# A change to a kernel

A Trainium2 kernel in raw Bass. Each change is traced through the code before it is run; then its result is given, and at the end why.

## The inputs

From the reference program:

~~~python
D_MODEL = 1024
BATCH = 1
SEQ = 512
DEPTH = 1
CHUNK = 64
Q_BLOCK = 128
MLA_HEADS = 8
MLA_NOPE = 64
MLA_ROPE = 32
MLA_V = 64
MLA_Q_RANK = 384
MLA_KV_RANK = 256
ROPE_THETA = 10000.0
RWKV_HEADS = 8
RWKV_HEAD = 64
RWKV_WIDTH = RWKV_HEADS * RWKV_HEAD
DECAY_RANK = 64
AAA_RANK = 64
GATE_RANK = 128
GN_EPS = 64e-5
N_GROUPS = 4
EXPERTS_PER_GROUP = 8
N_EXPERTS = N_GROUPS * EXPERTS_PER_GROUP
TOP_K_IN_GROUP = 2
EXPERT_FF = 256
RMS_EPS = 1e-6
N_BRANCHES = 2
NEG_INF = -1e30
MLA_IN = MLA_Q_RANK + MLA_KV_RANK + MLA_ROPE
RWKV_IN = 3 * RWKV_WIDTH + DECAY_RANK + AAA_RANK + GATE_RANK
GATE_IN = N_BRANCHES * D_MODEL
IN_WIDTH = MLA_IN + RWKV_IN + GATE_IN
IN_SPLITS = (MLA_Q_RANK, MLA_Q_RANK + MLA_KV_RANK, MLA_IN, MLA_IN + RWKV_IN)
RWKV_SPLITS = (RWKV_WIDTH, 2 * RWKV_WIDTH, 3 * RWKV_WIDTH, 3 * RWKV_WIDTH + DECAY_RANK, 3 * RWKV_WIDTH + DECAY_RANK + AAA_RANK)
kernel_name = 'hybrid_mla_rwkv7_hmoe_block'
~~~

The reference program's inputs, by name, type and shape:

~~~text
x: float32 [1, 512, 1024]
c: float32 [1, 1024]
positions: int32 [1, 512]
w_ada: float32 [1, 1024, 6144]
b_ada: float32 [1, 6144]
g_pre_mix: float32 [1, 1024]
g_post_mix: float32 [1, 1024]
g_pre_ffn: float32 [1, 1024]
g_post_ffn: float32 [1, 1024]
w_in: float32 [1, 1024, 4512]
g_cq: float32 [1, 384]
w_uq: float32 [1, 384, 768]
g_ckv: float32 [1, 256]
w_ukv: float32 [1, 256, 1024]
w_o_mla: float32 [1, 512, 1024]
mu_shift: float32 [1, 1792]
w_decay_up: float32 [1, 64, 512]
decay_bias: float32 [1, 512]
w_a_up: float32 [1, 64, 512]
a_bias: float32 [1, 512]
w_g_up: float32 [1, 128, 512]
k_k: float32 [1, 512]
k_a: float32 [1, 512]
r_k: float32 [1, 8, 64]
lnx_w: float32 [1, 512]
lnx_b: float32 [1, 512]
w_o_rwkv: float32 [1, 512, 1024]
w_out: float32 [1, 1024, 1024]
w_router_group: float32 [1, 1024, 4]
b_router_group: float32 [1, 4]
w_router_expert: float32 [1, 1024, 32]
b_router_expert: float32 [1, 32]
w_exp_gate: float32 [1, 32, 1024, 256]
w_exp_up: float32 [1, 32, 1024, 256]
w_exp_down: float32 [1, 32, 256, 1024]
~~~

## The kernel

This version passes the check below. Parts that the changes do not touch are left out, as marked.

~~~python
import math
from contextlib import ExitStack
import numpy as np
import concourse.bass as bass
from concourse import mybir
F32 = mybir.dt.float32
I32 = mybir.dt.int32
ALU = mybir.AluOpType
ACT = mybir.ActivationFunctionType
AX = mybir.AxisListType
P = 128
S = 512
D = 1024
NT = S // P
ND = D // P
HEADS = 8
NOPE, ROPE, VD = 64, 32, 64
QR, KVR = 384, 256
RW = 512
NJ = RW // P
ZR = 3 * RW + 64 + 64 + 128
NZ = ZR // P
C_CKV, C_KR, C_ZR = QR, QR + KVR, QR + KVR + ROPE
C_GATE = C_ZR + ZR
NE, NG, EG, FF = 32, 4, 8, 256
ATT_SCALE = 1.0 / math.sqrt(NOPE + ROPE)
RMS_EPS, GN_EPS = 1e-6, 64e-5
DECAY = -math.exp(-0.5)
CH = 128
NC = S // CH
LEVELS = 7
NEG = -1e30
ROPE_THETA = 10000.0
ROUND = 1.5 * 2.0 ** 23
TWO_PI = 2 * math.pi
ROWS = {}
# ... lines 37 to 42 left out
NROWS = _at
def two_pi_parts():
    def short(x, bits):
        m, e = math.frexp(x)
        return math.ldexp(round(m * 2 ** bits) / 2 ** bits, e)
    a = short(TWO_PI, 11)
    b = short(TWO_PI - a, 11)
    return a, b, float(np.float32(TWO_PI - a - b))
def job_list():
    jobs = ["par", "ada0", "ada1", "ada2", "ada3"]
# ... lines 53 to 89 left out
    for hf in range(2):
# ... lines 91 to 94 left out
    jobs += [f"lg{i}" for i in range(NT)]
    return jobs
def layer(nc, I, out):
    JOBS = {n: i for i, n in enumerate(job_list())}
    TP1, TP2, TP3 = two_pi_parts()
    with ExitStack() as ctx:
        arena = ctx.enter_context(nc.sbuf_tensor("arena", [P, 206 * 256], F32))
        ps = ctx.enter_context(nc.psum_tensor("ps", [P, 8, 512], F32))
        def at(kb, *shape):
            n = 1
            for s in shape:
                n *= s
            v = arena[:, int(kb * 256):int(kb * 256) + n]
            if len(shape) == 1:
                return v
            names = [chr(97 + i) for i in range(len(shape))]
            return v.rearrange(f"p ({' '.join(names)}) -> p {' '.join(names)}", **dict(zip(names, shape)))
        sems = {}
        def sem(name):
            if name not in sems:
                sems[name] = ctx.enter_context(nc.semaphore(name))
            return sems[name]
        psum_full = [sem(f"psum_full{b}") for b in range(8)]
        psum_free = [sem(f"psum_free{b}") for b in range(8)]
        SLOT, NSLOT = 16, 3
        HT = at(48, ND, S)
        X = at(64, NT, D)
        SQ = at(64, 5, S)
        Q, K, V = at(64, HEADS, S), at(80, HEADS, S), at(96, NT, RW)
        CQ, CKV, KR, KRS = at(104, 3, S), at(110, 2, S), at(114, S), at(116, S)
        OT = at(118, NJ, S)
        ZS = at(126, NZ, S)
        RAW = at(154, 4, S + 1)
        PROWS = at(104, P)
        IDXP, IDXF, IDXX = (at(k, P).bitcast(I32) for k in (104.5, 105, 105.5))
        POSI = at(106, S).bitcast(I32)
        ACC = at(163, 2, S)
        TR = at(167, 5, S)
        SWK = at(180, 8, 32)
        COS, SIN = at(181, S), at(183, S)
        PR, PT = at(163, 3, S), at(169, 2, NT, S)
        AR = at(64, NJ, NC, 2, CH)
        CUM = KT = at(80, NJ, S)
        RESET = BT = at(88, NJ, S)
        G, SW, AA = at(96, NJ, S), at(104, NJ, S), at(154, NJ, S)
        T1, KK = at(163, NJ, S), at(171, NJ, S)
        RZ, KZ, VZ = ZS[:, 0:4], ZS[:, 4:8], ZS[:, 8:12]
        XI, XT, SA = at(104, HEADS, CH), at(108, HEADS, CH), at(112, HEADS, VD)
        BTOK, KTOK, VTOK, ST = at(114, RW), at(116, RW), at(150, RW), at(152, NJ, VD)
        TOK = [BTOK, KTOK, VTOK]
        MOFF = at(154, 2, HEADS, CH)
        MR, NR = at(163, HEADS, 2 * CH), at(171, HEADS, 2 * CH)
        P1, RHS = at(179, HEADS, CH), at(183, HEADS, VD)
        BONUS, YT = RZ, KZ
        GA, GB, MIX = at(163, 4, S), at(171, 4, S), at(80, ND, S)
        XN2, YACC, JUNK = at(126, NT, D), at(142, NT, D), at(104, D)
        ACTT, SIL, TUP = at(80, 2, 2, S), at(88, 2, 2, S), at(108, S)
        IDENT, XU, MASKS, MASK2 = at(185, P), at(185.5, P), at(186, LEVELS, P), at(189.5, 2, P)
        BO, BOM, ONES, PAR = at(190.5, P), at(191, P), at(191.5, P), at(192, P)
        GROW = at(192.5, 2, D)
        COLS = at(200.5, 160)
        MODA1, MODB1, MODA2, MODB2 = (COLS[:, 8 * i:8 * i + 8] for i in range(4))
        OMKA, SS2, RS2, SIGN = COLS[:, 32:36], COLS[:, 36:40], COLS[:, 40:44], COLS[:, 44:45]
        SSY, SS4 = COLS[:, 48:56], COLS[:, 56:60]
        SILC, SS, RSTD = COLS[:, 64:72], COLS[:, 72:76], COLS[:, 76:80]
        RSUM, RINV = COLS[:, 96:128], COLS[:, 128:160]
        WR = at(201.25, ND, 36)
        MX, NMX = at(202.5, 32), at(202.75, 32)
        MID, FDEC = at(203, NJ, NC), at(203.25, NJ, NC)
        COMB = at(203.5, NT, NE)
        BR = at(204, 36)
        LOGITS = at(163, NT, 36)
        GHOT, GEXP = at(164, NT, NG), at(164.25, NT, NG)
        EIN, ETMP, HOT1, HOT2 = (at(164.5 + 0.25 * k, NT, EG) for k in range(4))
        GMX, PSEL, EMX1, EMX2, E21, W1, TMX, DUM = (at(165.5 + 0.0625 * k, NT) for k in range(8))
        RANKW, CB = at(166, 8), at(166.25, 2, NT)
        EW = [(at(24 * s, ND, FF), at(24 * s + 8, ND, FF), at(24 * s + 16, 2, D)) for s in range(2)]
        def par(v, j=None):
            a, k = ROWS[v]
            return PAR[:, a:a + k] if j is None else PAR[:, a + j:a + j + 1]
        def wsrc(w, c0, n, k=ND):
            return w[:, c0:c0 + n].rearrange("(k p) n -> p k n", p=P)
        W = {n: I[n][0] for n in ("w_ada", "w_in", "w_uq", "w_ukv", "w_o_mla", "w_o_rwkv", "w_out")}
# ... lines 178 to 187 left out
        for hf in range(2):
# ... lines 189 to 193 left out
        SEQ = {n: i for i, (n, _, _) in enumerate(items)}
        NPARTS = {"uq": 12, "ukv": 4, "ups": 3, "oo0": 2, "oo1": 2}
# ... lines 196 to 204 left out
        def wbuf(name, *shape):
            return at(SLOT * (SEQ[name] % NSLOT), *shape)
        def wait_weights(eng, name):
            i = SEQ[name]
            eng.wait_ge(sem(f"w_landed{i % NSLOT}"), landed[i])
        def full(eng, job):
            n = JOBS[job]
            eng.wait_ge(psum_full[n % 8], n // 8 + 1)
        def bank_of(job):
            return JOBS[job] % 8
        def bank(job):
            return ps[:, JOBS[job] % 8, :]
        block = ctx.enter_context(nc.Block())
        LAST_JOB = {"cq": "cq2", "kv": "krs", "r": "z3", "k": "z7", "vv": "z11", "wag": "z13", "uq": "qn3",
                    "ukv": "v3", "ups": "ug3", "ga0": "ga0_3", "ga1": "ga1_3", "gb0": "gb0_3", "gb1": "gb1_3",
                    "oo0": "or0_3", "oo1": "or1_3", "wo0": "yo3_0", "wo1": "yo3_1"}
        UNITS = [(h, q) for h in range(HEADS) for q in range(NT)]
        BASE = [sum(1 for n in JOBS.values() if n % 8 == b) for b in range(8)]
        N0 = len(JOBS)
        def MOE_SEQ(n):
            return sum(1 for m in range(N0, n) if m % 8 == n % 8)
        def drained(eng, job):
            n = JOBS[job]
            eng.wait_ge(psum_free[n % 8], n // 8 + 1)
        def flat(name):
            v = I[name]
            return v.rearrange("a h c -> a (h c)") if len(v.shape) == 3 else v
        @block.sync
        def _(sp):
            for name, (a, k) in ROWS.items():
                sp.dma_start(PROWS[a:a + k, :], flat(name).rearrange("a (k p) -> (a k) p", p=P)).then_inc(sem("rows_landed"), 16)
            sp.dma_start(POSI, I["positions"].partition_broadcast(P).rearrange("p a s -> p (a s)")).then_inc(sem("pos_landed"), 16)
            sp.dma_start(X, I["x"][0].rearrange("(i p) d -> p i d", p=P)).then_inc(sem("x_landed"), 16)
            for i, (name, who, src) in enumerate(items):
                if i >= NSLOT:
# ... lines 240 to 258 left out
                elif name == "ukv":
                    u, w4 = wbuf(name, 2, 2, 512), src.rearrange("p k (h c) -> p k h c", h=HEADS)
                    for k in range(2):
                        for n in range(2):
                            sp.dma_start(u[:, k, n, :].rearrange("p (h c) -> p h c", h=HEADS),
                                         w4[:, k, :, 64 * n:64 * n + 64]).then_inc(landed_sem, 16)
                elif name[:2] == "oo":
                    u = wbuf(name, 2, 4, 512)
                    for n in range(2):
                        sp.dma_start(u[:, n], src[n]).then_inc(landed_sem, 16)
                else:
                    sp.dma_start(wbuf(name, src.shape[1], src.shape[2]), src).then_inc(landed_sem, 16)
                if name == "ada3":
                    sp.dma_start(GROW[:, 0, :], I["g_post_mix"].partition_broadcast(P).rearrange("p a s -> p (a s)")).then_inc(sem("grow_landed"), 16)
                    sp.dma_start(GROW[:, 1, :], I["g_post_ffn"].partition_broadcast(P).rearrange("p a s -> p (a s)")).then_inc(sem("grow_landed"), 16)
                    sp.dma_start(WR[:, :, 0:NG], wsrc(I["w_router_group"][0], 0, NG)).then_inc(sem("wr_landed"), 16)
                    sp.dma_start(WR[:, :, NG:], wsrc(I["w_router_expert"][0], 0, NE)).then_inc(sem("wr_landed"), 16)
                    sp.dma_start(BR[0:1, 0:NG], I["b_router_group"]).then_inc(sem("wr_landed"), 16)
                    sp.dma_start(BR[0:1, NG:], I["b_router_expert"]).then_inc(sem("wr_landed"), 16)
            full(sp, f"y{NC - 1}_1")
            sp.dma_start(X, I["x"][0].rearrange("(i p) d -> p i d", p=P)).then_inc(sem("x_landed"), 16)
            full(sp, "yo3_1")
            with sp.Fori(0, NE // 2) as i:
                for s in range(2):
                    last = N0 + 12 * s + 11
                    sp.wait_ge(psum_full[last % 8], BASE[last % 8] + 3 * i + MOE_SEQ(last) - 2)
                    e = i * 2 + s
                    ew = sem(f"expert_landed{s}")
                    sp.dma_start(EW[s][0], I["w_exp_gate"][0, bass.ds(e, 1)].rearrange("a (k p) n -> p (a k) n", p=P)).then_inc(ew, 16)
                    sp.dma_start(EW[s][1], I["w_exp_up"][0, bass.ds(e, 1)].rearrange("a (k p) n -> p (a k) n", p=P)).then_inc(ew, 16)
                    sp.dma_start(EW[s][2], I["w_exp_down"][0, bass.ds(e, 1)].rearrange("a (k p) n -> p (a k) n", p=P)).then_inc(ew, 16)
            for i in range(NT):
                sp.wait_ge(sem("out_ready"), i + 1)
                sp.dma_start(out[0, i * P:(i + 1) * P, :], X[:, i, :]).then_inc(sem("out_stored"), 16)
            sp.wait_ge(sem("out_stored"), 16 * NT)
        @block.gpsimd
        def _(pool):
            step = [0]
            def link(ins):
                step[0] += 1
                ins.then_inc(sem("pool_step"), 1)
                pool.wait_ge(sem("pool_step"), step[0])
            nc.gpsimd.iota(IDXP, [[0, P]], base=0, channel_multiplier=1).then_inc(sem("iota"), 1)
            pool.wait_ge(sem("iota"), 1)
            nc.gpsimd.iota(IDXF, [[1, P]], base=0, channel_multiplier=0).then_inc(sem("iota"), 1)
            pool.wait_ge(sem("iota"), 2)
            nc.gpsimd.memset(ONES, 1.0).then_inc(sem("ones"), 1)
            pool.wait_ge(sem("ones"), 1)
            link(nc.gpsimd.memset(RAW[:, :, 0:1], 0.0))
            wait_weights(pool, "kv")
            kv = wbuf("kv", ND, 288)
            link(nc.gpsimd.tensor_copy(SWK[:, :, 0:16], kv[:, :, 272:288]))
            nc.gpsimd.tensor_copy(SWK[:, :, 16:32], kv[:, :, 256:272]).then_inc(sem("swk"), 1)
            pool.wait_ge(sem("swk"), 1)
            full(pool, "z0")
            link(nc.gpsimd.memset(Q[96:100], 1.0))
            link(nc.gpsimd.affine_select(out=Q[96:100], in_=Q[96:100], compare_op=ALU.is_ge, fill=0.0, base=0,
                                        pattern=[[0, HEADS], [1, S]], channel_multiplier=-P))
            link(nc.gpsimd.affine_select(out=Q[96:100], in_=Q[96:100], compare_op=ALU.is_ge, fill=0.0, base=63,
                                        pattern=[[0, HEADS], [-1, S]], channel_multiplier=P))
            link(nc.gpsimd.memset(K[96:100], NEG))
            link(nc.gpsimd.affine_select(out=K[96:100], in_=K[96:100], compare_op=ALU.is_ge, fill=0.0, base=-64,
                                        pattern=[[0, HEADS], [1, S]], channel_multiplier=-P))
            nc.gpsimd.affine_select(out=K[96:100], in_=K[96:100], compare_op=ALU.is_ge, fill=0.0, base=127, pattern=[[0, HEADS], [-1, S]], channel_multiplier=P).then_inc(sem("chunk_mask"), 1)
            pool.wait_ge(sem("chunk_mask"), 1)
            pool.wait_ge(sem("k_rope0"), 1)
            nc.gpsimd.tensor_copy(K[64:96, 1:HEADS, :], K[64:96, 0:1, :].to_broadcast([32, HEADS - 1, S])).then_inc(sem("k_rope"), 1)
            pool.wait_ge(sem("k_rope"), 1)
            for c in range(NC):
                if c > 0:
                    full(pool, f"sa{c - 1}")
                for g in range(2):
                    drained(pool, f"mr{c}_{g}_0")
                    drained(pool, f"mr{c}_{g}_1")
                    mt = MR[:, 4 * g:4 * g + 4, 0:CH]
                    xt = XT[:, 4 * g:4 * g + 4, :]
                    link(nc.gpsimd.tensor_tensor(xt, mt, MASKS[:, 0:1, :].to_broadcast([P, 4, CH]), ALU.mult))
                    nc.gpsimd.tensor_tensor(xt, xt, IDENT.unsqueeze(1).to_broadcast([P, 4, CH]), ALU.add).then_inc(sem("xt_start"), 1)
                    pool.wait_ge(sem("xt_start"), 2 * c + g + 1)
                for l in range(1, LEVELS):
                    for g in range(2):
                        if l > 2:
                            full(pool, f"p{c}_{l - 2}_{g}")
                        nc.gpsimd.tensor_tensor(MOFF[:, l % 2, 4 * g:4 * g + 4, :], MR[:, 4 * g:4 * g + 4, 0:CH], MASKS[:, l:l + 1, :].to_broadcast([P, 4, CH]), ALU.mult).then_inc(sem("moff"), 1)
                        pool.wait_ge(sem("moff"), 2 * ((LEVELS - 1) * c + l - 1) + g + 1)
        @block.tensor
        def _(pe):
            T = nc.tensor
            state = {"n": 0}
            def fill(job):
                n = JOBS[job]
                assert n == state["n"], (job, n, state["n"])
                state["n"] += 1
                if n >= 8:
                    pe.wait_ge(psum_free[n % 8], n // 8)
                return ps[:, n % 8, :]
            def project(job, lhs, rhs, n_k, o=None):
                b = fill(job)
                o = b if o is None else o(b)
                for k in range(n_k):
                    mm = T.matmul(o, lhs(k), rhs(k), start=(k == 0), stop=(k == n_k - 1))
                mm.then_inc(psum_full[bank_of(job)], 1)
# ... lines 361 to 374 left out
            pe.wait_ge(sem("rows_landed"), 16 * len(ROWS))
# ... lines 376 to 502 left out
                def stage(job, g, lhs, rhs):
                    b = fill(job)
                    for j in range(4):
                        mm = T.matmul(b[:, j * P:(j + 1) * P], lhs[:, 4 * g + j, :], rhs[:, 4 * g + j, :], start=True, stop=True)
                    mm.then_inc(psum_full[bank_of(job)], 1)
                for l in range(1, LEVELS):
                    for g in range(2):
                        pe.wait_ge(sem("moff"), 2 * ((LEVELS - 1) * c + l - 1) + g + 1)
# ... lines 511 to 593 left out
            for i in range(NT):
                for n in range(2):
                    w = wbuf(f"wo{n}", ND, 512)
                    project(f"yo{i}_{n}", lambda k: MIX[:, k, i * P:(i + 1) * P], lambda k: w[:, k, :], ND)
            pe.wait_ge(sem("xn2"), 4)
            for j in range(ND):
                b = fill(f"hT{j}")
                for i in range(NT):
                    mm = T.transpose(b[:, i * P:(i + 1) * P], XN2[:, i, j * P:(j + 1) * P], IDENT)
                mm.then_inc(psum_full[bank_of(f"hT{j}")], 1)
            for j in range(ND):
                drained(pe, f"hT{j}")
            pe.wait_ge(sem("wr_landed"), 64)
            for i in range(NT):
# ... lines 608 to 610 left out
                mm = T.matmul(b[:, 0:36], ONES[0:1, :], BR[0:1, :], start=False, stop=True)
                mm.then_inc(psum_full[bank_of(f"lg{i}")], 1)
            with pe.Fori(0, NE // 2) as it:
                for s in range(2):
                    pe.wait_ge(sem(f"expert_landed{s}"), 48 * it + 48)
                    for m in range(12):
                        n = N0 + 12 * s + m
                        pe.wait_ge(psum_free[n % 8], BASE[n % 8] + 3 * it + MOE_SEQ(n))
                        b = ps[:, n % 8, :]
                        if m < 4:
                            w, t = EW[s][m // 2], m % 2
                            for k in range(ND):
                                mm = T.matmul(b, w[:, k, t * P:(t + 1) * P], HT[:, k, :], start=(k == 0), stop=(k == ND - 1))
                        else:
                            i, hf = (m - 4) // 2, (m - 4) % 2
                            if m == 4:
                                pe.wait_ge(sem("act_ready"), 4 * it + 2 * s + 2)
                            for k in range(2):
                                mm = T.matmul(b, ACTT[:, s, k, i * P:(i + 1) * P], EW[s][2][:, k, hf * 512:(hf + 1) * 512],
                                              start=(k == 0), stop=(k == 1))
                        mm.then_inc(psum_full[n % 8], 1)
        @block.scalar
        def _(act):
            step = [0]
            def link(ins):
                step[0] += 1
                ins.then_inc(sem("act_step"), 1)
                act.wait_ge(sem("act_step"), step[0])
            A = nc.scalar.activation
            for i in range(NT):
                if i == 0:
                    act.wait_ge(sem("x_landed"), 16)
                link(A(K[:, 0:2, :].rearrange("p a s -> p (a s)"), X[:, i, :], ACT.Square, accum_out=SS[:, i:i + 1]))
            nc.scalar.copy(SS[:, 0:4], SS[:, 0:4]).then_inc(sem("x_ss"), 1)
            act.wait_ge(sem("x_ss"), 1)
            act.wait_ge(sem("x_var"), 1)
# ... lines 647 to 805 left out
            for j in range(1, ND, 2):
                full(act, f"hT{j}")
                A(HT[:, j, :], bank(f"hT{j}"), ACT.Identity, bias=MODB2[:, j:j + 1], scale=MODA2[:, j:j + 1]).then_inc(psum_free[bank_of(f"hT{j}")], 1)
                drained(act, f"hT{j}")
            act.wait_ge(sem("gmax"), 1)
            A(GEXP, GEXP, ACT.Exp).then_inc(sem("gexp"), 1)
            act.wait_ge(sem("gexp"), 1)
            act.wait_ge(sem("emax"), 1)
            A(E21, E21, ACT.Exp).then_inc(sem("eexp"), 1)
            act.wait_ge(sem("eexp"), 1)
            with act.Fori(0, NE // 2) as it:
                for s in range(2):
                    for m in range(2):
                        n = N0 + 12 * s + m
                        act.wait_ge(psum_full[n % 8], BASE[n % 8] + 3 * it + MOE_SEQ(n) + 1)
                        A(SIL[:, s, m, :], ps[:, n % 8, :], ACT.Silu).then_inc(psum_free[n % 8], 1)
            act.wait_ge(sem("y_fin"), 1)
            for i in range(NT):
                link(A(JUNK, YACC[:, i, :], ACT.Square, accum_out=SS[:, i:i + 1]))
            nc.scalar.copy(SS, SS).then_inc(sem("fin_ss"), 1)
            act.wait_ge(sem("fin_ss"), 1)
            act.wait_ge(sem("fin_var"), 1)
            A(SS, SS, ACT.Sqrt).then_inc(sem("fin_sqrt"), 1)
            act.wait_ge(sem("fin_sqrt"), 1)
        @block.vector
        def _(dve):
            step = [0]
            def link(ins):
                step[0] += 1
                ins.then_inc(sem("dve_step"), 1)
                dve.wait_ge(sem("dve_step"), step[0])
            v = nc.vector
            dve.wait_ge(sem("iota"), 2)
            link(v.tensor_tensor(IDXX, IDXP, IDXF, ALU.bitwise_xor))
            link(v.tensor_copy(XU, IDXX))
# ... lines 841 to 1161 left out
                v.tensor_scalar(XN2[:, i, :], X[:, i, :], RS2[:, i:i + 1], None, ALU.mult).then_inc(sem("xn2"), 1)
                dve.wait_ge(sem("xn2"), i + 1)
# ... lines 1164 to 1195 left out
            first_max(ETMP, EG, EMX2, HOT2)
            v.tensor_tensor(E21, EMX2, EMX1, ALU.subtract).then_inc(sem("emax"), 1)
            dve.wait_ge(sem("emax"), 1)
            dve.wait_ge(sem("eexp"), 1)
# ... lines 1200 to 1203 left out
            link(v.tensor_tensor(HOT1, HOT1, W1.unsqueeze(2).to_broadcast([P, NT, EG]), ALU.mult))
            link(v.tensor_tensor(HOT2, HOT2, E21.unsqueeze(2).to_broadcast([P, NT, EG]), ALU.mult))
            link(v.tensor_tensor(HOT1, HOT1, HOT2, ALU.add))
            for g in range(NG):
                link(v.tensor_tensor(COMB[:, :, g * EG:(g + 1) * EG], HOT1, GHOT[:, :, g:g + 1].to_broadcast([P, NT, EG]), ALU.mult))
            link(v.memset(YACC, 0.0))
            with dve.Fori(0, NE // 2) as it:
                for s in range(2):
                    cb = CB[:, s]
                    v.tensor_copy(cb, COMB[:, :, bass.ds(it * 2 + s, 1)].rearrange("p i o -> p (i o)")).then_inc(sem("comb_step"), 1)
                    for m in range(2, 12):
                        n = N0 + 12 * s + m
                        dve.wait_ge(psum_full[n % 8], BASE[n % 8] + 3 * it + MOE_SEQ(n) + 1)
                        b = ps[:, n % 8, :]
                        if m < 4:
                            g = n - 2
                            dve.wait_ge(psum_free[g % 8], BASE[g % 8] + 3 * it + MOE_SEQ(g) + 1)
                            v.tensor_tensor(ACTT[:, s, m - 2, :], b, SIL[:, s, m - 2, :], ALU.mult).then_inc(sem("act_ready"), 1)
                            dve.wait_ge(sem("act_ready"), 4 * it + 2 * s + m - 1)
                            v.tensor_copy(DUM, DUM).then_inc(psum_free[n % 8], 1)
                        else:
                            i, hf = (m - 4) // 2, (m - 4) % 2
                            y = YACC[:, i, hf * 512:(hf + 1) * 512]
                            if m == 4:
                                dve.wait_ge(sem("comb_step"), 2 * it + s + 1)
                            v.scalar_tensor_tensor(y, b, cb[:, i:i + 1], y, ALU.mult, ALU.add).then_inc(psum_free[n % 8], 1)
            v.tensor_copy(DUM, DUM).then_inc(sem("y_fin"), 1)
            dve.wait_ge(sem("y_fin"), 1)
            dve.wait_ge(sem("fin_ss"), 1)
            v.tensor_scalar(SS, SS, 1.0 / D, RMS_EPS, ALU.mult, ALU.add).then_inc(sem("fin_var"), 1)
            dve.wait_ge(sem("fin_var"), 1)
            dve.wait_ge(sem("fin_sqrt"), 1)
            link(v.reciprocal(SS, SS))
            for i in range(NT):
                link(v.scalar_tensor_tensor(YACC[:, i, :], YACC[:, i, :], SS[:, i:i + 1], GROW[:, 1, :], ALU.mult, ALU.mult))
                v.tensor_tensor(X[:, i, :], X[:, i, :], YACC[:, i, :], ALU.add).then_inc(sem("out_ready"), 1)
                dve.wait_ge(sem("out_ready"), i + 1)
_INS = ['x', 'c', 'positions', 'w_ada', 'b_ada', 'g_pre_mix', 'g_post_mix', 'g_pre_ffn', 'g_post_ffn',
        'w_in', 'g_cq', 'w_uq', 'g_ckv', 'w_ukv', 'w_o_mla', 'mu_shift', 'w_decay_up', 'decay_bias',
# ... lines 1243 to 1245 left out
def kernel(**inputs):
# ... lines 1247 to 1252 left out
    for name in _INS:
        a = _np.ascontiguousarray(inputs[name])
        arrays[f"in_{name}"] = a
        aps[name] = nc.dram_tensor(f"in_{name}", a.shape, _mybir.dt.from_np(a.dtype), kind="ExternalInput").ap()
    freq = _np.tile((ROPE_THETA ** (-_np.arange(0, ROPE, 2) / ROPE)).astype(_np.float32), 128 // (ROPE // 2))[None, :]
    arrays["rope_inv_freq"] = freq
    aps["inv_freq"] = nc.dram_tensor("rope_inv_freq", freq.shape, _mybir.dt.float32, kind="ExternalInput").ap()
    out = nc.dram_tensor("out_0", (1, S, D), _mybir.dt.float32, kind="ExternalOutput").ap()
# ... lines 1261 to 1264 left out
~~~

## The check

Each version is built for the chip and then run in the instruction-level simulator with its race detector on. The run must end, and the outputs must be finite and agree with the reference within bounds. A version can fail by a data race, a semaphore race, a deadlock, NaN or inf, wrong values, a read of memory that it has not written, or a refusal by the build. The simulator fills memory that was never written with NaN and refuses most reads of bytes that still belong to an earlier tile.

## Change 1, to the kernel above

~~~diff
--- before.py
+++ after.py
@@ -5,6 +5,7 @@
 from concourse import mybir
 F32 = mybir.dt.float32
 I32 = mybir.dt.int32
+U32 = mybir.dt.uint32
 ALU = mybir.AluOpType
 ACT = mybir.ActivationFunctionType
 AX = mybir.AxisListType
@@ -29,6 +30,10 @@
 CH = 128
 NC = S // CH
 LEVELS = 7
+CAP = 128
+XBLK = (2 * S - 1) // CAP
+NBLK = NE + XBLK
+FAR = 1 << 20
 NEG = -1e30
 ROPE_THETA = 10000.0
 ROUND = 1.5 * 2.0 ** 23
@@ -92,13 +97,16 @@
             jobs += [f"{k}{hf}_{j}" for j in range(4)]
     jobs += [f"yo{i}_{n}" for i in range(NT) for n in range(2)]
     jobs += [f"hT{j}" for j in range(ND)]
-    jobs += [f"lg{i}" for i in range(NT)]
+    jobs += [f"lg{i}" for i in range(NT)] + ["rank"]
     return jobs
 def layer(nc, I, out):
     JOBS = {n: i for i, n in enumerate(job_list())}
     TP1, TP2, TP3 = two_pi_parts()
     with ExitStack() as ctx:
         arena = ctx.enter_context(nc.sbuf_tensor("arena", [P, 206 * 256], F32))
+        XD = nc.dram_tensor("normed_tokens", [S, D], F32).ap()
+        YD = nc.dram_tensor("expert_rows", [2 * S, D], F32).ap()
+        TABD = nc.dram_tensor("block_table", [P * NBLK, 4], I32).ap()
         ps = ctx.enter_context(nc.psum_tensor("ps", [P, 8, 512], F32))
         def at(kb, *shape):
             n = 1
@@ -147,8 +155,13 @@
         P1, RHS = at(179, HEADS, CH), at(183, HEADS, VD)
         BONUS, YT = RZ, KZ
         GA, GB, MIX = at(163, 4, S), at(171, 4, S), at(80, ND, S)
-        XN2, YACC, JUNK = at(126, NT, D), at(142, NT, D), at(104, D)
-        ACTT, SIL, TUP = at(80, 2, 2, S), at(88, 2, 2, S), at(108, S)
+        XN2, YS, JUNK = at(126, NT, D), at(126, NT, D), at(104, D)
+        TUP = at(108, S)
+        XG, HG, YB = at(48, 3, D), at(104, 3, ND, P), at(142, 3, D)
+        SIL, ACTB, ACTT = at(154, 3, FF), at(157, 3, FF), at(160, 3, 2, P)
+        EW = [(at(k, ND, 2, FF), at(k + 16, 2, D)) for k in (0, 24, 80)]
+        GU_BANK = (2, 3, 7)
+        YL = at(0, NT, 2, D)
         IDENT, XU, MASKS, MASK2 = at(185, P), at(185.5, P), at(186, LEVELS, P), at(189.5, 2, P)
         BO, BOM, ONES, PAR = at(190.5, P), at(191, P), at(191.5, P), at(192, P)
         GROW = at(192.5, 2, D)
@@ -167,8 +180,19 @@
         GHOT, GEXP = at(164, NT, NG), at(164.25, NT, NG)
         EIN, ETMP, HOT1, HOT2 = (at(164.5 + 0.25 * k, NT, EG) for k in range(4))
         GMX, PSEL, EMX1, EMX2, E21, W1, TMX, DUM = (at(165.5 + 0.0625 * k, NT) for k in range(8))
-        RANKW, CB = at(166, 8), at(166.25, 2, NT)
-        EW = [(at(24 * s, ND, FF), at(24 * s + 8, ND, FF), at(24 * s + 16, 2, D)) for s in range(2)]
+        RANKW = at(166, 8)
+        SEL = at(170, 3, NT, NE)
+        RANK, CNT = at(171.5, NT, NE), at(172, NE)
+        EXTRA, INCL, EIDX, STMP = at(172.25, NE), at(172.5, NE), at(172.75, NE), at(173, NT, NE)
+        RK, EK, XK, QK, QT = (at(173.5 + 0.03125 * k, NT) for k in range(5))
+        OVT, OVS, BIDX = at(174, XBLK, NE), at(182, XBLK), at(182.25, XBLK)
+        OVE, OVN = at(182.5, XBLK).bitcast(I32), at(182.75, 1).bitcast(I32)
+        TOK4, EIDI, BIDI = at(183, NT).bitcast(I32), at(183.25, NE).bitcast(I32), at(183.5, XBLK).bitcast(I32)
+        REC = at(184, 2, NT, 4).bitcast(I32)
+        ROWI = at(184.25, 2, NT).bitcast(I32)
+        GI, SR = at(184.375, 3, 4).bitcast(I32), at(184.5, 3, 4).bitcast(I32)
+        TAB = at(166.25, NBLK, 4).bitcast(I32)
+        DEFT = at(179, NBLK, 4).bitcast(I32)
         def par(v, j=None):
             a, k = ROWS[v]
             return PAR[:, a:a + k] if j is None else PAR[:, a + j:a + j + 1]
@@ -220,9 +244,6 @@
                     "oo0": "or0_3", "oo1": "or1_3", "wo0": "yo3_0", "wo1": "yo3_1"}
         UNITS = [(h, q) for h in range(HEADS) for q in range(NT)]
         BASE = [sum(1 for n in JOBS.values() if n % 8 == b) for b in range(8)]
-        N0 = len(JOBS)
-        def MOE_SEQ(n):
-            return sum(1 for m in range(N0, n) if m % 8 == n % 8)
         def drained(eng, job):
             n = JOBS[job]
             eng.wait_ge(psum_free[n % 8], n // 8 + 1)
@@ -277,16 +298,39 @@
                     sp.dma_start(BR[0:1, NG:], I["b_router_expert"]).then_inc(sem("wr_landed"), 16)
             full(sp, f"y{NC - 1}_1")
             sp.dma_start(X, I["x"][0].rearrange("(i p) d -> p i d", p=P)).then_inc(sem("x_landed"), 16)
+            def load_expert(e, s, landed_sem):
+                g, d = EW[s]
+                for n, w in enumerate(("w_exp_gate", "w_exp_up")):
+                    sp.dma_start(g[:, :, n, :], I[w][0, bass.ds(e, 1)].rearrange("a (k p) n -> p (a k) n", p=P)).then_inc(sem(landed_sem), 16)
+                sp.dma_start(d, I["w_exp_down"][0, bass.ds(e, 1)].rearrange("a (k p) n -> p (a k) n", p=P)).then_inc(sem(landed_sem), 16)
             full(sp, "yo3_1")
-            with sp.Fori(0, NE // 2) as i:
-                for s in range(2):
-                    last = N0 + 12 * s + 11
-                    sp.wait_ge(psum_full[last % 8], BASE[last % 8] + 3 * i + MOE_SEQ(last) - 2)
-                    e = i * 2 + s
-                    ew = sem(f"expert_landed{s}")
-                    sp.dma_start(EW[s][0], I["w_exp_gate"][0, bass.ds(e, 1)].rearrange("a (k p) n -> p (a k) n", p=P)).then_inc(ew, 16)
-                    sp.dma_start(EW[s][1], I["w_exp_up"][0, bass.ds(e, 1)].rearrange("a (k p) n -> p (a k) n", p=P)).then_inc(ew, 16)
-                    sp.dma_start(EW[s][2], I["w_exp_down"][0, bass.ds(e, 1)].rearrange("a (k p) n -> p (a k) n", p=P)).then_inc(ew, 16)
+            for b in range(3):
+                load_expert(b, b, f"expert_landed{b}")
+            sp.wait_ge(sem("table_default"), 1)
+            sp.dma_start(TABD.rearrange("(p b) c -> p b c", p=P), DEFT).then_inc(sem("table_cleared"), 16)
+            for i in range(NT):
+                sp.wait_ge(sem("xn2"), i + 1)
+                sp.dma_start(XD[i * P:(i + 1) * P, :], XN2[:, i, :]).then_inc(sem("xn_stored"), 16)
+            sp.wait_ge(sem("table_filled"), 16 * 2 * NT)
+            sp.dma_start(TAB, TABD.rearrange("(p b) c -> p b c", p=P)).then_inc(sem("table_landed"), 16)
+            with sp.Fori(0, 9) as i:
+                for j in range(3):
+                    b = i * 3 + 3 + j
+                    sp.wait_ge(sem("dn_full"), b * 2 - 4)
+                    load_expert(b, j, f"expert_landed{j}")
+            for b in (30, 31):
+                sp.wait_ge(sem("dn_full"), 2 * b - 4)
+                load_expert(b, b % 3, f"expert_landed{b % 3}")
+            sp.wait_ge(sem("overflow_known"), 1)
+            more = sp.value_load(OVN[0:1, 0:1], min_val=0, max_val=XBLK)
+            with sp.If(more > 0):
+                with sp.Fori(0, XBLK) as i:
+                    sp.wait_ge(sem("dn_full"), i * 2 + 2 * NE)
+                    e = sp.value_load(OVE[0:1, bass.ds(i, 1)], min_val=0, max_val=NE - 1)
+                    load_expert(e, 0, "more_expert_landed")
+            sp.wait_ge(sem("rows_stored"), 1)
+            for i in range(NT):
+                sp.dma_start(YL[:, i, :, :], YD[2 * P * i:2 * P * (i + 1), :].rearrange("(p c) d -> p c d", c=2)).then_inc(sem(f"rows_landed{i}"), 16)
             for i in range(NT):
                 sp.wait_ge(sem("out_ready"), i + 1)
                 sp.dma_start(out[0, i * P:(i + 1) * P, :], X[:, i, :]).then_inc(sem("out_stored"), 16)
@@ -341,6 +385,69 @@
                             full(pool, f"p{c}_{l - 2}_{g}")
                         nc.gpsimd.tensor_tensor(MOFF[:, l % 2, 4 * g:4 * g + 4, :], MR[:, 4 * g:4 * g + 4, 0:CH], MASKS[:, l:l + 1, :].to_broadcast([P, 4, CH]), ALU.mult).then_inc(sem("moff"), 1)
                         pool.wait_ge(sem("moff"), 2 * ((LEVELS - 1) * c + l - 1) + g + 1)
+            nc.gpsimd.iota(TOK4, [[P, NT]], base=0, channel_multiplier=1).then_inc(sem("route_iota"), 1)
+            nc.gpsimd.iota(EIDI, [[1, NE]], base=0, channel_multiplier=0).then_inc(sem("route_iota"), 1)
+            nc.gpsimd.iota(BIDI, [[1, XBLK]], base=0, channel_multiplier=0).then_inc(sem("route_iota"), 1)
+            full(pool, "hT0")
+            nc.gpsimd.iota(DEFT, [[4, NBLK], [1, 4]], base=FAR, channel_multiplier=4 * NBLK).then_inc(sem("table_default"), 1)
+            for i in range(NT):
+                full(pool, f"lg{i}")
+            link(nc.gpsimd.memset(XG, 0.0))
+            pool.wait_ge(sem("records"), 1)
+            pool.wait_ge(sem("table_cleared"), 16)
+            for k in range(2):
+                for i in range(NT):
+                    nc.gpsimd.indirect_dma_start(TABD, bass.IndirectOffsetOnAxis(ap=ROWI[:, k, i:i + 1].bitcast(U32), axis=0),
+                                                 REC[:, k, i, :], None).then_inc(sem("table_filled"), 16)
+            pool.wait_ge(sem("table_landed"), 16)
+            pool.wait_ge(sem("xn_stored"), 16 * NT)
+            def gather(b, s, landed_sem):
+                link_to(nc.gpsimd.tensor_copy(GI[:, s, :], TAB[:, bass.ds(b, 1), :].rearrange("p a c -> p (a c)")), "gi", b)
+                nc.gpsimd.indirect_dma_start(XG[:, s, :], None, XD, bass.IndirectOffsetOnAxis(ap=GI[:, s, 0:1].bitcast(U32), axis=0),
+                                             bounds_check=S - 1, oob_is_err=False).then_inc(sem(landed_sem), 16)
+            def record(b, s):
+                link_to(nc.gpsimd.tensor_copy(SR[:, s, :], TAB[:, bass.ds(b, 1), :].rearrange("p a c -> p (a c)")), "sr_ready", b)
+            def link_to(ins, name, b):
+                ins.then_inc(sem(name), 1)
+                pool.wait_ge(sem(name), b + 1)
+            def scatter(b, s, stored_sem):
+                for n in range(2):
+                    pool.wait_ge(sem(f"dn_free{n}"), b + 1)
+                nc.gpsimd.indirect_dma_start(YD, bass.IndirectOffsetOnAxis(ap=SR[:, s, 1:2].bitcast(U32), axis=0), YB[:, s, :], None,
+                                             bounds_check=2 * S - 1, oob_is_err=False).then_inc(sem(stored_sem), 16)
+            for b in range(3):
+                gather(b, b, f"xg_landed{b}")
+            record(0, 0)
+            for b in (1, 2):
+                pool.wait_ge(sem("xp_full"), 2 * b)
+                gather(b + 2, (b + 2) % 3, f"xg_landed{(b + 2) % 3}")
+                record(b, b)
+                scatter(b - 1, b - 1, f"yb_stored{b - 1}")
+            with pool.Fori(0, 9) as i:
+                for j in range(3):
+                    b = i * 3 + 3 + j
+                    pool.wait_ge(sem("xp_full"), b * 2)
+                    gather(b + 2, (j + 2) % 3, f"xg_landed{(j + 2) % 3}")
+                    pool.wait_ge(sem(f"yb_stored{j}"), i * 16 + 16)
+                    record(b, j)
+                    scatter(b - 1, (j + 2) % 3, f"yb_stored{(j + 2) % 3}")
+            for b in (30, 31):
+                pool.wait_ge(sem(f"yb_stored{b % 3}"), 160)
+                record(b, b % 3)
+                scatter(b - 1, (b - 1) % 3, f"yb_stored{(b - 1) % 3}")
+            scatter(31, 1, "yb_stored1")
+            for s, n in enumerate((11, 11, 10)):
+                pool.wait_ge(sem(f"yb_stored{s}"), 16 * n)
+            more = pool.value_load(OVN[0:1, 0:1], min_val=0, max_val=XBLK)
+            with pool.If(more > 0):
+                with pool.Fori(0, XBLK) as i:
+                    b = i + NE
+                    pool.wait_ge(sem("xp_full"), b * 2)
+                    gather(b, 0, "more_landed")
+                    record(b, 0)
+                    scatter(b, 0, "more_stored")
+                    pool.wait_ge(sem("more_stored"), i * 16 + 16)
+            nc.gpsimd.tensor_copy(GI[:, 0, 3:4], GI[:, 0, 2:3]).then_inc(sem("rows_stored"), 1)
         @block.tensor
         def _(pe):
             T = nc.tensor
@@ -610,25 +717,86 @@
                     T.matmul(b[:, 0:36], HT[:, k, i * P:(i + 1) * P], WR[:, k, :], start=(k == 0), stop=False)
                 mm = T.matmul(b[:, 0:36], ONES[0:1, :], BR[0:1, :], start=False, stop=True)
                 mm.then_inc(psum_full[bank_of(f"lg{i}")], 1)
-            with pe.Fori(0, NE // 2) as it:
-                for s in range(2):
-                    pe.wait_ge(sem(f"expert_landed{s}"), 48 * it + 48)
-                    for m in range(12):
-                        n = N0 + 12 * s + m
-                        pe.wait_ge(psum_free[n % 8], BASE[n % 8] + 3 * it + MOE_SEQ(n))
-                        b = ps[:, n % 8, :]
-                        if m < 4:
-                            w, t = EW[s][m // 2], m % 2
-                            for k in range(ND):
-                                mm = T.matmul(b, w[:, k, t * P:(t + 1) * P], HT[:, k, :], start=(k == 0), stop=(k == ND - 1))
-                        else:
-                            i, hf = (m - 4) // 2, (m - 4) % 2
-                            if m == 4:
-                                pe.wait_ge(sem("act_ready"), 4 * it + 2 * s + 2)
-                            for k in range(2):
-                                mm = T.matmul(b, ACTT[:, s, k, i * P:(i + 1) * P], EW[s][2][:, k, hf * 512:(hf + 1) * 512],
-                                              start=(k == 0), stop=(k == 1))
-                        mm.then_inc(psum_full[n % 8], 1)
+            b = fill("rank")
+            pe.wait_ge(sem("sel"), 1)
+            for i in range(NT):
+                for m in range(i + 1):
+                    T.matmul(b[:, i * NE:(i + 1) * NE], ONES if m < i else MASK2[:, 0, :], SEL[:, 2, m, :], start=(m == 0), stop=(m == i))
+            for m in range(NT):
+                mm = T.matmul(b[:, NT * NE:(NT + 1) * NE], ONES, SEL[:, 2, m, :], start=(m == 0), stop=(m == NT - 1))
+            mm.then_inc(psum_full[bank_of("rank")], 1)
+            for n in range(8):
+                pe.wait_ge(psum_free[n], BASE[n])
+            def xp(b, s, first=False):
+                for n in range(2):
+                    if not first:
+                        pe.wait_ge(sem("xp_free"), b * 2 + n - 1)
+                    for k in range(4):
+                        mm = T.transpose(ps[:, n, k * P:(k + 1) * P], XG[:, s, (4 * n + k) * P:(4 * n + k + 1) * P], IDENT)
+                    mm.then_inc(sem("xp_full"), 1)
+            def gu(b, s):
+                pe.wait_ge(sem("xp_free"), b * 2 + 2)
+                for k in range(ND):
+                    mm = T.matmul(ps[:, GU_BANK[s], :], HG[:, s, k, :], EW[s][0][:, k].rearrange("p a n -> p (a n)"),
+                                  start=(k == 0), stop=(k == ND - 1))
+                mm.then_inc(sem("gu_full"), 1)
+            def at_(b, s):
+                pe.wait_ge(sem("act_ready"), b + 1)
+                for k in range(2):
+                    mm = T.transpose(ps[:, 4, k * P:(k + 1) * P], ACTB[:, s, k * P:(k + 1) * P], IDENT)
+                mm.then_inc(sem("at_full"), 1)
+            def dn(b, s, first=False):
+                pe.wait_ge(sem("at_free"), b + 1)
+                for n in range(2):
+                    if not first:
+                        pe.wait_ge(sem(f"dn_free{n}"), b)
+                    for k in range(2):
+                        mm = T.matmul(ps[:, 5 + n, :], ACTT[:, s, k, :], EW[s][1][:, k, n * 512:(n + 1) * 512],
+                                      start=(k == 0), stop=(k == 1))
+                    mm.then_inc(sem("dn_full"), 1)
+            pe.wait_ge(sem("xg_landed0"), 16)
+            xp(0, 0, True)
+            pe.wait_ge(sem("expert_landed0"), 48)
+            gu(0, 0)
+            pe.wait_ge(sem("xg_landed1"), 16)
+            xp(1, 1)
+            pe.wait_ge(sem("expert_landed1"), 48)
+            gu(1, 1)
+            at_(0, 0)
+            pe.wait_ge(sem("xg_landed2"), 16)
+            xp(2, 2)
+            dn(0, 0, True)
+            with pe.Fori(0, 9) as i:
+                for j in range(3):
+                    b, s = i * 3 + 2 + j, (2 + j) % 3
+                    pe.wait_ge(sem(f"expert_landed{s}"), (i + (2 + j) // 3) * 48 + 48)
+                    gu(b, s)
+                    at_(b - 1, (s + 2) % 3)
+                    pe.wait_ge(sem(f"xg_landed{j}"), i * 16 + 32)
+                    xp(b + 1, j)
+                    dn(b - 1, (s + 2) % 3)
+            for b in (29, 30, 31):
+                s = b % 3
+                pe.wait_ge(sem(f"expert_landed{s}"), 48 * (b // 3 + 1))
+                gu(b, s)
+                at_(b - 1, (b - 1) % 3)
+                if b < 31:
+                    pe.wait_ge(sem(f"xg_landed{(b + 1) % 3}"), 16 * ((b + 1) // 3 + 1))
+                    xp(b + 1, (b + 1) % 3)
+                dn(b - 1, (b - 1) % 3)
+            at_(31, 1)
+            dn(31, 1)
+            pe.wait_ge(sem("overflow_known"), 1)
+            more = pe.value_load(OVN[0:1, 0:1], min_val=0, max_val=XBLK)
+            with pe.If(more > 0):
+                with pe.Fori(0, XBLK) as i:
+                    b = i + NE
+                    pe.wait_ge(sem("more_landed"), i * 16 + 16)
+                    xp(b, 0)
+                    pe.wait_ge(sem("more_expert_landed"), i * 48 + 48)
+                    gu(b, 0)
+                    at_(b, 0)
+                    dn(b, 0)
         @block.scalar
         def _(act):
             step = [0]
@@ -813,20 +981,47 @@
             act.wait_ge(sem("emax"), 1)
             A(E21, E21, ACT.Exp).then_inc(sem("eexp"), 1)
             act.wait_ge(sem("eexp"), 1)
-            with act.Fori(0, NE // 2) as it:
-                for s in range(2):
-                    for m in range(2):
-                        n = N0 + 12 * s + m
-                        act.wait_ge(psum_full[n % 8], BASE[n % 8] + 3 * it + MOE_SEQ(n) + 1)
-                        A(SIL[:, s, m, :], ps[:, n % 8, :], ACT.Silu).then_inc(psum_free[n % 8], 1)
-            act.wait_ge(sem("y_fin"), 1)
-            for i in range(NT):
-                link(A(JUNK, YACC[:, i, :], ACT.Square, accum_out=SS[:, i:i + 1]))
+            def silu(b, s):
+                act.wait_ge(sem("gu_full"), b + 1)
+                A(SIL[:, s, :], ps[:, GU_BANK[s], 0:FF], ACT.Silu).then_inc(sem("sil_ready"), 1)
+            def take_x(b, s):
+                for n in range(2):
+                    act.wait_ge(sem("xp_full"), b * 2 + n + 1)
+                    for k in range(4 * n, 4 * n + 4):
+                        ins = A(HG[:, s, k, :], ps[:, n, (k % 4) * P:(k % 4 + 1) * P], ACT.Identity, bias=MODB2[:, k:k + 1],
+                                scale=MODA2[:, k:k + 1])
+                    ins.then_inc(sem("xp_free"), 1)
+            def take_y(b, s):
+                act.wait_ge(sem("dn_full"), b * 2 + 2)
+                act.wait_ge(sem("sr_ready"), b + 1)
+                A(YB[:, s, 512:], ps[:, 6, :], ACT.Copy, scale=SR[:, s, 2:3].bitcast(F32)).then_inc(sem("dn_free1"), 1)
+            take_x(0, 0)
+            silu(0, 0)
+            take_x(1, 1)
+            with act.Fori(0, 10) as i:
+                for j in range(3):
+                    b, s = i * 3 + 1 + j, (1 + j) % 3
+                    silu(b, s)
+                    take_x(b + 1, (s + 1) % 3)
+                    take_y(b - 1, j)
+            silu(31, 1)
+            take_y(30, 0)
+            take_y(31, 1)
+            act.wait_ge(sem("overflow_known"), 1)
+            more = act.value_load(OVN[0:1, 0:1], min_val=0, max_val=XBLK)
+            with act.If(more > 0):
+                with act.Fori(0, XBLK) as i:
+                    b = i + NE
+                    take_x(b, 0)
+                    silu(b, 0)
+                    take_y(b, 0)
+            for i in range(NT):
+                act.wait_ge(sem("y_fin"), i + 1)
+                link(A(JUNK, YS[:, i, :], ACT.Square, accum_out=SS[:, i:i + 1]))
             nc.scalar.copy(SS, SS).then_inc(sem("fin_ss"), 1)
             act.wait_ge(sem("fin_ss"), 1)
             act.wait_ge(sem("fin_var"), 1)
             A(SS, SS, ACT.Sqrt).then_inc(sem("fin_sqrt"), 1)
-            act.wait_ge(sem("fin_sqrt"), 1)
         @block.vector
         def _(dve):
             step = [0]
@@ -1201,42 +1396,92 @@
             link(v.reciprocal(W1, W1))
             link(v.tensor_tensor(W1, W1, PSEL, ALU.mult))
             link(v.tensor_tensor(E21, E21, W1, ALU.mult))
-            link(v.tensor_tensor(HOT1, HOT1, W1.unsqueeze(2).to_broadcast([P, NT, EG]), ALU.mult))
-            link(v.tensor_tensor(HOT2, HOT2, E21.unsqueeze(2).to_broadcast([P, NT, EG]), ALU.mult))
-            link(v.tensor_tensor(HOT1, HOT1, HOT2, ALU.add))
-            for g in range(NG):
-                link(v.tensor_tensor(COMB[:, :, g * EG:(g + 1) * EG], HOT1, GHOT[:, :, g:g + 1].to_broadcast([P, NT, EG]), ALU.mult))
-            link(v.memset(YACC, 0.0))
-            with dve.Fori(0, NE // 2) as it:
-                for s in range(2):
-                    cb = CB[:, s]
-                    v.tensor_copy(cb, COMB[:, :, bass.ds(it * 2 + s, 1)].rearrange("p i o -> p (i o)")).then_inc(sem("comb_step"), 1)
-                    for m in range(2, 12):
-                        n = N0 + 12 * s + m
-                        dve.wait_ge(psum_full[n % 8], BASE[n % 8] + 3 * it + MOE_SEQ(n) + 1)
-                        b = ps[:, n % 8, :]
-                        if m < 4:
-                            g = n - 2
-                            dve.wait_ge(psum_free[g % 8], BASE[g % 8] + 3 * it + MOE_SEQ(g) + 1)
-                            v.tensor_tensor(ACTT[:, s, m - 2, :], b, SIL[:, s, m - 2, :], ALU.mult).then_inc(sem("act_ready"), 1)
-                            dve.wait_ge(sem("act_ready"), 4 * it + 2 * s + m - 1)
-                            v.tensor_copy(DUM, DUM).then_inc(psum_free[n % 8], 1)
-                        else:
-                            i, hf = (m - 4) // 2, (m - 4) % 2
-                            y = YACC[:, i, hf * 512:(hf + 1) * 512]
-                            if m == 4:
-                                dve.wait_ge(sem("comb_step"), 2 * it + s + 1)
-                            v.scalar_tensor_tensor(y, b, cb[:, i:i + 1], y, ALU.mult, ALU.add).then_inc(psum_free[n % 8], 1)
-            v.tensor_copy(DUM, DUM).then_inc(sem("y_fin"), 1)
-            dve.wait_ge(sem("y_fin"), 1)
+            dve.wait_ge(sem("route_iota"), 3)
+            link(v.tensor_copy(EIDX, EIDI))
+            link(v.tensor_copy(BIDX, BIDI))
+            for k, hot in enumerate((HOT1, HOT2)):
+                for g in range(NG):
+                    link(v.tensor_tensor(SEL[:, k, :, g * EG:(g + 1) * EG], hot, GHOT[:, :, g:g + 1].to_broadcast([P, NT, EG]), ALU.mult))
+            v.tensor_tensor(SEL[:, 2], SEL[:, 0], SEL[:, 1], ALU.add).then_inc(sem("sel"), 1)
+            full(dve, "rank")
+            link(v.tensor_copy(RANK.rearrange("p i e -> p (i e)"), bank("rank")[:, 0:NT * NE]))
+            v.tensor_copy(CNT, bank("rank")[:, NT * NE:(NT + 1) * NE]).then_inc(psum_free[bank_of("rank")], 1)
+            drained(dve, "rank")
+            def steps(out_, x, tmp, most):
+                link(v.tensor_scalar(out_, x, CAP - 0.5, None, ALU.is_gt))
+                for m in range(2, most // CAP + 1):
+                    link(v.tensor_scalar(tmp, x, m * CAP - 0.5, None, ALU.is_gt))
+                    link(v.tensor_tensor(out_, out_, tmp, ALU.add))
+            link(v.tensor_scalar(CNT, CNT, 1.0, None, ALU.subtract))
+            steps(EXTRA, CNT, STMP[:, 0, :], S - 1)
+            link(v.tensor_scalar(STMP[:, 0, :], EXTRA, 0.0, 1.0, ALU.mult, ALU.add))
+            link(v.tensor_tensor_scan(INCL, STMP[:, 0, :], EXTRA, 0.0, ALU.mult, ALU.add))
+            link(v.tensor_tensor(EXTRA, INCL, EXTRA, ALU.subtract))
+            link(v.tensor_tensor(OVT, INCL.unsqueeze(1).to_broadcast([P, XBLK, NE]), BIDX.unsqueeze(2).to_broadcast([P, XBLK, NE]), ALU.is_le))
+            link(v.tensor_reduce(OVS, OVT, AX.X, ALU.add))
+            link(v.tensor_scalar(OVS, OVS, NE - 1.0, None, ALU.min))
+            link(v.tensor_copy(OVE, OVS))
+            v.tensor_copy(OVN, INCL[:, NE - 1:NE]).then_inc(sem("overflow_known"), 1)
+            link(v.memset(REC, 0))
+            for k, w in enumerate((W1, E21)):
+                for src, dst in ((RANK, RK), (EIDX.unsqueeze(1).to_broadcast([P, NT, NE]), EK),
+                                 (EXTRA.unsqueeze(1).to_broadcast([P, NT, NE]), XK)):
+                    link(v.tensor_tensor(STMP, SEL[:, k], src, ALU.mult))
+                    link(v.tensor_reduce(dst, STMP, AX.X, ALU.add))
+                steps(QK, RK, QT, S - 1)
+                link(v.scalar_tensor_tensor(RK, QK, -float(CAP), RK, ALU.mult, ALU.add))
+                link(v.tensor_scalar(XK, XK, NE - 1.0, None, ALU.add))
+                link(v.tensor_tensor(XK, XK, QK, ALU.add))
+                link(v.tensor_tensor(XK, XK, EK, ALU.subtract))
+                link(v.tensor_scalar(QK, QK, 1.0, None, ALU.min))
+                link(v.tensor_tensor(XK, XK, QK, ALU.mult))
+                link(v.tensor_tensor(XK, XK, EK, ALU.add))
+                link(v.scalar_tensor_tensor(RK, RK, float(NBLK), XK, ALU.mult, ALU.add))
+                link(v.tensor_copy(ROWI[:, k, :], RK))
+                link(v.tensor_copy(REC[:, k, :, 0], TOK4))
+                link(v.tensor_scalar(REC[:, k, :, 1], TOK4, 2.0, float(k), ALU.mult, ALU.add))
+                link(v.tensor_copy(REC[:, k, :, 2].bitcast(F32), w))
+            v.tensor_copy(DUM, XK).then_inc(sem("records"), 1)
+            def act_mul(b, s):
+                dve.wait_ge(sem("sil_ready"), b + 1)
+                v.tensor_tensor(ACTB[:, s, :], ps[:, GU_BANK[s], FF:], SIL[:, s, :], ALU.mult).then_inc(sem("act_ready"), 1)
+            def take_act(b, s):
+                dve.wait_ge(sem("at_full"), b + 1)
+                v.tensor_copy(ACTT[:, s].rearrange("p k t -> p (k t)"), ps[:, 4, 0:2 * P]).then_inc(sem("at_free"), 1)
+            def take_y(b, s):
+                dve.wait_ge(sem("dn_full"), b * 2 + 1)
+                dve.wait_ge(sem("sr_ready"), b + 1)
+                v.tensor_scalar(YB[:, s, 0:512], ps[:, 5, :], SR[:, s, 2:3].bitcast(F32), None, ALU.mult).then_inc(sem("dn_free0"), 1)
+            act_mul(0, 0)
+            with dve.Fori(0, 10) as i:
+                for j in range(3):
+                    b, s = i * 3 + 1 + j, (1 + j) % 3
+                    take_act(b - 1, j)
+                    act_mul(b, s)
+                    take_y(b - 1, j)
+            take_act(30, 0)
+            act_mul(31, 1)
+            take_y(30, 0)
+            take_act(31, 1)
+            take_y(31, 1)
+            more = dve.value_load(OVN[0:1, 0:1], min_val=0, max_val=XBLK)
+            with dve.If(more > 0):
+                with dve.Fori(0, XBLK) as i:
+                    b = i + NE
+                    act_mul(b, 0)
+                    take_act(b, 0)
+                    take_y(b, 0)
+            for i in range(NT):
+                dve.wait_ge(sem(f"rows_landed{i}"), 16)
+                v.tensor_tensor(YS[:, i, :], YL[:, i, 0, :], YL[:, i, 1, :], ALU.add).then_inc(sem("y_fin"), 1)
             dve.wait_ge(sem("fin_ss"), 1)
             v.tensor_scalar(SS, SS, 1.0 / D, RMS_EPS, ALU.mult, ALU.add).then_inc(sem("fin_var"), 1)
             dve.wait_ge(sem("fin_var"), 1)
             dve.wait_ge(sem("fin_sqrt"), 1)
             link(v.reciprocal(SS, SS))
             for i in range(NT):
-                link(v.scalar_tensor_tensor(YACC[:, i, :], YACC[:, i, :], SS[:, i:i + 1], GROW[:, 1, :], ALU.mult, ALU.mult))
-                v.tensor_tensor(X[:, i, :], X[:, i, :], YACC[:, i, :], ALU.add).then_inc(sem("out_ready"), 1)
+                link(v.scalar_tensor_tensor(YS[:, i, :], YS[:, i, :], SS[:, i:i + 1], GROW[:, 1, :], ALU.mult, ALU.mult))
+                v.tensor_tensor(X[:, i, :], X[:, i, :], YS[:, i, :], ALU.add).then_inc(sem("out_ready"), 1)
                 dve.wait_ge(sem("out_ready"), i + 1)
 _INS = ['x', 'c', 'positions', 'w_ada', 'b_ada', 'g_pre_mix', 'g_post_mix', 'g_pre_ffn', 'g_post_ffn',
         'w_in', 'g_cq', 'w_uq', 'g_ckv', 'w_ukv', 'w_o_mla', 'mu_shift', 'w_decay_up', 'decay_bias',
~~~

### Trace

1. Hunks in order.
- Constants: CAP=128, XBLK=1023//128=7, NBLK=39, FAR=2^20.
- Job list: `"rank"` is appended after lg3. DRAM tensors XD, YD and TABD are added.
- Arena: XG 48-60, HG 104-116, YB 142-154, SIL/ACTB/ACTT 154-163, EW at 0, 24 and 80, YL 0-32. Routing tables sit in 166.25-184.6, with TOK4 183, EIDI 183.25, BIDI 183.5, DEFT 179.
- SP: three experts are preloaded, then 29 more; table clear and reload; XN2 store; overflow branch; YL loads.
- Pool: three iotas, DEFT, XG memset, 8 table scatters, gathers and row scatters.
- PE: rank matmuls, then xp/gu/at_/dn on banks 0, 1, 2/3/7, 4, 5/6.
- ACT: silu, take_x, take_y. DVE: routing arithmetic, act_mul, take_act, take_y, final sum.

2. Rank matmuls. Do the `start=True` groups in one bank harm each other? They are sequential: group i ends before i+1 begins, and columns are disjoint (0:32 to 128:160). Clearing bits leaves finished data, as the Trainium skill's PSUM page states. MASK2's contents are in left-out lines. `fill("rank")` follows lg3 in JOBS order, and BASE is recomputed with it. PE then waits `psum_free[n], BASE[n]` on every bank before xp reuses them.

3. Routing arithmetic. With count 129, CNT-1=128 > 127.5, so EXTRA=1. The rank-128 token has QK=1, RK=0, XK=31+excl+1-E, and then +E gives 32+excl, the first overflow block. Extra blocks total at most 1023//128=7. The largest row is 127*39+38=4991, inside the 4992 rows of TABD. The scan multiplies state by STMP=1 and adds EXTRA, a running sum. OVT counts experts with INCL<=b, the owning expert. This closes.

4. Unfilled table rows. DEFT yields indices at or above 2^20. The gather has `bounds_check=S - 1, oob_is_err=False` and YD has `2 * S - 1`, so those rows are skipped. XG rows are zero from the memset or stale but finite. The weight bits are tiny as a float. Clearing precedes scattering by `table_cleared`, and the reload waits `table_filled` at 128 = 16*8. Every one of the 1024 YD rows is written once (2*token+k).

5. PE ring. Block 3 writes bank 2 in gu(3); bank 2 was read by silu(0) and act_mul(0). PE passed `act_ready` 1 in at_(0), and act_mul(0) waited for sil_ready, so both reads are done. For bank 4, at_(b) follows dn(b-1), which waited `at_free` b. Bank 0: xp(b) waits xp_free 2b-1, the first half of take_x(b-1); bank 1 waits 2b. Banks 5/6 wait `dn_free{n}` b. All close.

6. Slot reuse in SBUF. Gather(b+2) writes XG slot (b-1)%3 after xp_full>=2b, which means xp(b-1) ended. HG slot b is rewritten after xp_full of b, later on PE than gu(b-3). Record(3,0) waits yb_stored0 at 16. Record(30,0) waits 160: slot 0 has stored 0,3,...,27, ten blocks. The last waits are 11, 11, 10 blocks, 32 in all. Take_y waits `sr_ready`, so YB is not rewritten before its scatter ended.

7. Expert loads. b=3 waits dn_full 2, dn(0) complete. b=29 waits 54, b=31 waits 58, dn(28). PE's waits in the loop: trip i=0, j=0 is slot 2 at 48; j=1 is slot 0 at 96. The last trip, i=8, j=2, is b=28, slot 1, at 480: slot 1 has blocks 1,4,...,28, ten loads. This holds. The overflow branch starts at dn_full 64 and all engines read the same OVN.

8. Region reuse at entry. EW loads follow yo3_1, the last MIX reader. XG 48-60 lies inside HT, and the memset follows the lg waits. YL over EW follows `rows_stored`, after all stores. DEFT at 179 lies under P1 (179-183) but follows `full(pool, "hT0")`. YS shares bytes with XN2, whose store was awaited by pool through xn_stored before any gather.

9. The three iotas stand before that hT0 wait. What owns 183-185 then? `P1, RHS = at(179, HEADS, CH), at(183, HEADS, VD)`: RHS is 8*64=512 floats, 2 KiB, bytes 183-185 KiB. TOK4 at 183 is floats 0..3 of RHS head 0. EIDI at 183.25 starts at float 64, so it covers head 1 columns 0..31. BIDI at 183.5 is head 2 columns 0..6.

10. Which wait precedes `iota(TOK4...)`? The last ones are in the chunk loop at c=3, l=6: `full(pool, "p3_4_g")`, then `moff` at 2*(18+5)+2=48, pool's own increment. Nothing after that is awaited. At this time PE has not yet consumed the level-6 MOFF: its own loop waits `moff` for l=6 before working. The inverse XT of chunk 3 is therefore unfinished. The wait `full(pool, f"sa{c - 1}")` before XT is overwritten in the next chunk shows that sa{c} consumes what this loop builds. For c=3 pool never waits for sa3.

11. RHS is by its name and size the right-hand side of that solve. Its write and its read by the solve are in left-out lines, so their exact position is not seen. A solve needing the finished inverse reads RHS after level 6, with no wait in pool holding the iotas back. Its writer, on another engine, is likewise not ordered with them by any printed line. Either order is damaging: RHS loses 43 words per partition, or EIDI/TOK4 lose their values. In the passing code pool issued nothing after the last moff, so no such access existed.

12. Could an earlier wait still order it? `drained(pool, "mr3_...")` only covers MR evacuation, and `p3_4` only the fourth level. Neither covers a consumer of the sixth. The suspicion stands.

13. Remaining: the final sum waits rows_landed{i}; ACT waits y_fin i+1; dropping the fin_sqrt wait on ACT leaves no reader there. DVE narrow or PSUM operands: ACTB takes one PSUM input and one SBUF, legal. Pool touches no PSUM.

14. Weighing. The pipelined ring, counts and table arithmetic close. The one open access is the trio of pool iotas into 183-183.6 KiB while chunk 3's RHS is still live. The forecast is an unordered pair on those bytes, met in the last chunk, before any routing begins. Wrong values would be the consequence if it were not flagged. The reservation is that the RHS accesses themselves are in lines left out.

Verdict before the run: it fails with a data race (chance of passing: 20 in 100).

### Result

The version failed with a data race.

~~~text
RaceCondition: Single-core race (core 0)
WRITE(arena) without proper synchronization with prior op WRITE(arena) which is Pool instruction #83, but this WRITE is only synchronized with Pool instructions through #82.
Prior Instruction I-503 :  PL Iota wait:S[moff]>=48 out=[dt.int32@arena_set+46848:[[52736, 128], [1, 4]]] pattern=[[128, 4]] base=0 channel_multiplier=1  update:S[route_iota]++1
Current Instruction I-4442 : ACT TensorCopy wait:S[psum_full6]>=45 out=[dt.float32@arena_set+46848:[[52736, 128], [1, 256]]] in=[dt.float32@ps_set+3072:[[4096, 128], [1, 256]]]  update:S[psum_free6]++1
  Fi
~~~

## Trying a fix

Steps 9 to 12 found it: Pool #83, the `TOK4` iota waiting only for `moff` 48, writes four words from 46848 = 183 * 256. ACT's 256-word copy from `psum_full6` 45 starts there, likely chunk 3's `RHS`. All three iotas need the `hT0` wait first.

~~~diff
--- before.py
+++ after.py
@@ -386,8 +386,8 @@
                         nc.gpsimd.tensor_tensor(MOFF[:, l % 2, 4 * g:4 * g + 4, :], MR[:, 4 * g:4 * g + 4, 0:CH], MASKS[:, l:l + 1, :].to_broadcast([P, 4, CH]), ALU.mult).then_inc(sem("moff"), 1)
                         pool.wait_ge(sem("moff"), 2 * ((LEVELS - 1) * c + l - 1) + g + 1)
+            full(pool, "hT0")
             nc.gpsimd.iota(TOK4, [[P, NT]], base=0, channel_multiplier=1).then_inc(sem("route_iota"), 1)
             nc.gpsimd.iota(EIDI, [[1, NE]], base=0, channel_multiplier=0).then_inc(sem("route_iota"), 1)
             nc.gpsimd.iota(BIDI, [[1, XBLK]], base=0, channel_multiplier=0).then_inc(sem("route_iota"), 1)
-            full(pool, "hT0")
             nc.gpsimd.iota(DEFT, [[4, NBLK], [1, 4]], base=FAR, channel_multiplier=4 * NBLK).then_inc(sem("table_default"), 1)
             for i in range(NT):
~~~

PE signals `hT0` after the recurrence and after the bank drains it waited for, so the copy into 183 KiB and its PE readers precede the iotas. DVE still waits for `route_iota` 3, and `hT0` needs none of those counts, so no deadlock arises. Space is unchanged. The remaining risk is a second fault in the large routed section, or a left-out user of the new regions; its printed rings and counts close on a recount. Chance of passing: 77 in 100.

The patched version passed the check.

The pass confirms that placing all three iotas behind `full(pool, "hT0")` removes the reported race, and it showed no second fault. The patched version was not run on a chip. The patch cures the fault and keeps the whole change, but gives up the overlap of the iotas with the work between the last `moff` and `hT0`. The placing of the copy in chunk 3's `RHS` rests on left-out lines; the tries mark it as likely.

## Why change 1 failed

The deciding rule, in the message, is that a second write to the same bytes by another engine needs synchronization with the first. The copy was ordered with Pool only through the instruction before the iota. Before the change Pool issued nothing after its last mask product, so these bytes had no late Pool writer.

A chip is exposed as well, because the Trainium skill's page on the architecture calls unsynced concurrent access to the same memory a real hazard.

The trace in hindsight. The forecast was right. Steps 9 and 10 decided it and hold: they placed the iotas inside `RHS` and found no wait after `moff` 48. Step 11 rested on left-out lines for who writes and reads `RHS`. The message settles that an ACT copy writes those bytes, unordered with the iota; the reader of `RHS` is still unseen. Recounted, 4+32+7 = 43 words. The patched version passed, so no second fault lay behind this one in the check.

To carry over. When a change gives bytes a new name and writes them from an engine that used to be finished, list every older name over those bytes and find the wait that puts the new write after their last writer and reader. A wait placed one instruction too late leaves the earlier writes uncovered.
